# A change to a kernel

A Trainium2 kernel in raw Bass. Each change is traced through the code before it is run; then its result is given, and at the end why.

## The inputs

From the reference program:

~~~python
D_MODEL = 1024
BATCH = 1
SEQ = 128
DEPTH = 2
DEC_BATCH = 1
DEC_SEQ = 512
PAST_LEN = 128
GRID_W = 64
EPS = 1e-6
ROPE_BASE = 10000.0
Q_BLOCK = 128
N_BRANCH = 4
BRANCH_W = D_MODEL // 4
NA_HEADS = 4
NA_HEAD_DIM = 64
NA_KH = 8
NA_KW = 16
MLA_HEADS = 4
MLA_NOPE = 64
MLA_ROPE = 32
MLA_V = 64
MLA_Q_RANK = 384
MLA_KV_RANK = 256
DF_HEADS = 4
DF_HD = 32
DF_V = 64
SSM_HEADS = 4
SSM_P = 64
SSM_GROUPS = 2
SSM_N = 64
SSM_CONV = 3
SSM_CHUNK = 128
SSM_CONV_DIM = SSM_HEADS * SSM_P + 2 * SSM_GROUPS * SSM_N
N_EXPERTS = 16
EXPERT_FF = 1024
CAP_FACTOR = 2
IN_WIDTHS = (NA_HEADS * NA_HEAD_DIM, NA_HEADS * NA_HEAD_DIM, NA_HEADS * NA_HEAD_DIM,
             MLA_Q_RANK, MLA_KV_RANK, MLA_ROPE,
             DF_HEADS * 2 * DF_HD, DF_HEADS * 2 * DF_HD, DF_HEADS * DF_V,
             SSM_HEADS * SSM_P, SSM_HEADS * SSM_P, SSM_GROUPS * SSM_N, SSM_GROUPS * SSM_N, 2 * SSM_HEADS,
             N_BRANCH * D_MODEL)
IN_WIDTH = sum(IN_WIDTHS)
~~~

The reference program's inputs, by name, type and shape:

~~~text
x_prompt: float32 [1, 128, 1024]
x_sample: float32 [1, 512, 1024]
cache_na_k: float32 [1, 2, 128, 4, 64]
cache_na_v: float32 [1, 2, 128, 4, 64]
cache_mla_ckv: float32 [1, 2, 128, 256]
cache_mla_krope: float32 [1, 2, 128, 32]
cache_df_k: float32 [1, 2, 128, 4, 2, 32]
cache_df_v: float32 [1, 2, 128, 4, 64]
state_ssm: float32 [1, 2, 2, 4, 64, 64]
c: float32 [1, 1024]
c_ctx: float32 [1024]
mod_w: float32 [2, 1024, 6144]
mod_b: float32 [2, 6144]
norm1_g: float32 [2, 1024]
norm2_g: float32 [2, 1024]
w_in: float32 [2, 1024, 7080]
na_rel_bias: float32 [2, 4, 15, 31]
mla_q_norm_g: float32 [2, 384]
mla_kv_norm_g: float32 [2, 256]
mla_w_uq: float32 [2, 384, 384]
mla_w_ukv: float32 [2, 256, 512]
df_lambda: float32 [2, 4, 32]
df_subln_g: float32 [2, 64]
ssm_conv_w: float32 [2, 3, 512]
ssm_conv_b: float32 [2, 512]
ssm_dt_bias: float32 [2, 2, 4]
ssm_a_log: float32 [2, 2, 4]
ssm_d: float32 [2, 4]
ssm_norm_g: float32 [2, 256]
w_branch: float32 [2, 4, 256, 1024]
w_out: float32 [2, 1024, 1024]
router_w: float32 [2, 1024, 16]
exp_w_gate: float32 [2, 16, 1024, 1024]
exp_w_up: float32 [2, 16, 1024, 1024]
exp_w_down: float32 [2, 16, 1024, 1024]
final_norm_g: float32 [1024]
~~~

## The kernel

This version passes the check below. Parts that the changes do not touch are left out, as marked.

~~~python
import math
from contextlib import ExitStack, contextmanager
import numpy as np
import concourse.bass as bass
from concourse import mybir
F32 = mybir.dt.float32
F32R = mybir.dt.float32r
ALU = mybir.AluOpType
ACT = mybir.ActivationFunctionType
AXX = mybir.AxisListType.X
P = 128
D = 1024
KD = D // P
SAMPLE, PROMPT, CTX = 512, 128, 128
T = SAMPLE + PROMPT
NT = T // P
KEYS = SAMPLE + CTX + PROMPT
OWN_P = SAMPLE + CTX
DEPTH = 2
GRID_W = 64
ROWS = SAMPLE // GRID_W
EPS = 1e-6
HEADS = 4
# ... lines 24 to 26 left out
SLOTS = CAP_S + CAP_P
QR, KVR, ROPE = 384, 256, 32
# ... lines 29 to 35 left out
class Count:
    def __init__(self, sem):
        self.sem, self.n = sem, 0
    def mark(self, ins):
        self.n += 1
        ins.then_inc(self.sem, 1)
        return self.n
    def link(self, eng, ins):
        self.mark(ins)
        eng.wait_ge(self.sem, self.n)
class Load:
    def __init__(self, sem):
        self.sem, self.n = sem, 0
# ... lines 49 to 58 left out
        def sem(name):
            s = own.enter_context(nc.semaphore(name))
            sems.append(s.num)
            return s
        def sb(name, shape, dt=F32):
            return own.enter_context(nc.sbuf_tensor(name, shape, dt))
        block = ExitStack()
# ... lines 66 to 69 left out
def layer_row(ap, layer):
    names = " ".join(f"d{i}" for i in range(len(ap.shape) - 1))
    first, rest = ("d0", names.split(" ", 1)[1] if " " in names else "")
    return ap[bass.ds(layer, 1)].rearrange(f"l {names} -> (l {first}) {rest}".strip())
def chunk_columns(vec):
    return vec.rearrange("(c p) -> p c", p=P)
C_ID, C_LE, C_GE, C_ROT, C_BLK, C_ONE, C_SLOT, C_WIN = 0, 128, 256, 384, 512, 640, 768, 768 + SLOTS
# ... lines 77 to 81 left out
V_MODB, V_N1, V_N2, V_QG, V_KVG, V_SUB, V_CW, V_CB, V_DTB, V_ALOG, V_SD, V_SG, V_LAM = (
# ... lines 83 to 89 left out
K_NA, K_DF, K_CKV, K_KR, K_N = 0, 2, 4, 6, 7
# ... lines 91 to 99 left out
        g["ps"] = whole.enter_context(nc.psum_tensor("ps", [P, 8, 512], F32))
        g["cst"] = sb("cst", [P, C_END])
        g["x"] = sb("x", [P, KD, T])
        g["h"] = sb("h", [P, KD, T])
        g["vec"] = sb("vec", [P, V_END])
# ... lines 105 to 129 left out
                    tensor(attn, "kt", [P, K_N, KEYS])
                    tensor(attn, "qt", [P, 4, T])
                    tensor(attn, "v", [P, 6, 512])
                    tensor(attn, "cq", [P, 3, T])
# ... lines 134 to 160 left out
IN_RAW, EXPERT_RAW = [P, 2, KD, 2 * P + 4], [P, 4, KD, 512]
FEATURE_UNITS = FEATURE_CHUNKS // 2
def in_unit(i):
    return (i * 2 * P, 2 * P) if i < FEATURE_UNITS else (M_V + (i - FEATURE_UNITS) * IN_RAW[3], IN_RAW[3])
def load_in(sp, io, g, layer, i):
    c, n = in_unit(i)
    sp.dma_start(g["in_raw"][:, i % 2, :, 0:n], layer_row(io["w_mix"], layer).rearrange("(k p) n -> p k n", p=P)[:, :, c:c + n]).then_inc(
# ... lines 168 to 175 left out
def begin(nc, io, g):
    cond, silu, vec = g["cond"], g["silu"], g["vec"]
    with stage(nc) as (block, sem, sb):
# ... lines 179 to 185 left out
        def _(sp):
            sp.dma_start(cond[:], io["cond"]).then_inc(cond_loaded, 16)
            rest.start(sp, g["cst"][:], io["cst"])
            for i in range(MOD_A):
                part.load(sp, i)
            sp.dma_start(vec[:], layer_row(io["vec"], 0)).then_inc(vec_loaded, 16)
            rest.start(sp, g["x"][:], io["x"])
            rest.start(sp, g["fin"][:], io["fin"])
            sp.wait_ge(rest.sem, rest.total)
        @block.scalar
        def _(act):
            act.wait_ge(cond_loaded, 16)
            act.activation(th[:], cond[:], ACT.Tanh, scale=0.5).then_inc(tanh_done, 1)
        @block.tensor
        def _(pe):
            pe.wait_ge(chain.sem, 3)
            for i in range(MOD_A):
                part.products(pe, i)
            pe.wait_ge(rest.sem, 48)
            for i in range(MOD_A):
                part.columns(pe, i)
        @block.vector
        def _(v):
            chain.mark(v.memset(silu[:], 0.0))
            v.wait_ge(tanh_done, 1)
            chain.link(v, v.scalar_tensor_tensor(out=th2[:], in0=th[:], scalar=1.0, in1=cond[:], op0=ALU.add, op1=ALU.mult))
            chain.mark(v.tensor_scalar(silu[:, :, 0:2], th2[:], 0.5, None, ALU.mult))
            for i in range(MOD_A):
                part.copy(v, i)
            v.wait_ge(vec_loaded, 16)
            part.add_bias(v)
            part.gain(v, g["gs1"][:], 8, V_N1)
class Modulation:
    def __init__(self, io, g, layer, name, sem, sb, first, n, width, slots, bank, banks, held=0):
        self.io, self.g, self.layer, self.first, self.n, self.width = io, g, layer, first, n, width
        self.bank, self.banks, self.blocks = bank, banks, width // P
# ... lines 222 to 225 left out
        self.sums_done, self.rows_done, self.cols_done, self.added = (
            sem(name + "_mod_" + k) for k in ("sums_done", "rows_done", "cols_done", "added"))
    def sums(self, i):
        return self.g["ps"][:, self.bank + i % self.banks, 0:P]
    def columns_place(self):
        return self.g["ps"][:, self.bank, 256:256 + 2 * self.blocks * self.n]
    def load(self, sp, i):
        n = len(self.slots)
        if i >= n:
            sp.wait_ge(self.sums_done, i - n + 1)
        src = self.io["mod_w"][bass.ds(self.layer, 1)] if not isinstance(self.layer, int) else self.io["mod_w"][self.layer:self.layer + 1]
        c = self.first * P + i * self.width
        sp.dma_start(self.slots[i % n], src.rearrange("l (k p) n -> p (l k) n", p=P)[:, :, c:c + self.width]).then_inc(
            self.raw_loaded[i % n], 16)
    def products(self, pe, i):
# ... lines 241 to 250 left out
        last.then_inc(self.sums_done, 1)
    def copy(self, v, i):
        v.wait_ge(self.sums_done, i + 1)
# ... lines 254 to 256 left out
    def columns(self, pe, i):
        pe.wait_ge(self.rows_done, i + 1)
        picked = self.g["cst"][:, C_ID:C_ID + P].rearrange("p (q r) -> p q r", q=4)[:, :, 0:2]
# ... lines 260 to 265 left out
    def add_bias(self, v):
        a, z = self.first, self.first + self.blocks * self.n
        v.wait_ge(self.cols_done, self.n)
        v.tensor_tensor(self.g["mod"][:, a:z, :], self.columns_place().rearrange("p (a b) -> p a b", b=2),
                        self.g["vec"][:, V_MODB + a:V_MODB + z].unsqueeze(2).broadcast_to([P, z - a, 2]), ALU.add).then_inc(self.added, 1)
        v.wait_ge(self.added, 1)
    def gain(self, v, out, first, norm_gain):
        v.scalar_tensor_tensor(out=out, in0=self.g["mod"][:, first:first + KD, :], scalar=1.0,
                               in1=self.g["vec"][:, norm_gain:norm_gain + KD].unsqueeze(2).broadcast_to([P, KD, 2]),
# ... lines 275 to 278 left out
QW = T // 4
def norm(nc, g, name, gain, shift, fetch=None, store=None, keep=None, ahead=None):
    ps, x, h, cst = g["ps"], g["x"], g["h"], g["cst"]
    with stage(nc) as (block, sem, sb):
        ms = sb(name + "_ms", [P, QW])
        root = sb(name + "_root", [P, QW])
        rstd = sb(name + "_rstd", [P, QW])
        xn = sb(name + "_xn", [P, 4, T])
        sq_ready, sums_done, ms_ready, root_ready, rstd_ready, spread_done, xn_ready, h_ready = (
            sem(name + s) for s in ("_sq_ready", "_sums_done", "_ms_ready", "_root_ready", "_rstd_ready", "_spread_done", "_xn_ready", "_h_ready"))
        vsq_ready = sem(name + "_vector_sq_ready")
        def quarters(a):
            return a.rearrange("p (q t) -> p q t", q=4)
        sums, spread = ps[:, 4, 0:QW], ps[:, 4:8, 0:QW]
# ... lines 293 to 300 left out
        def _(sp):
            if fetch:
                fetch(sp)
            if ahead:
                for i in range(2, MOD_A):
                    part.load(sp, i)
                sp.dma_start(g["vec"][:], layer_row(io["vec"], next_layer)).then_inc(vec_loaded, 16)
            if keep is not None:
                sp.dma_start(keep, x[:]).then_inc(kept, 16)
                sp.wait_ge(kept, 16)
            if store is not None:
                for k in range(KD):
                    sp.wait_ge(h_ready, k + 1)
                    sp.dma_start(store[:, k], h[:, k]).then_inc(stored, 16)
                sp.wait_ge(stored, 16 * KD)
        @block.scalar
        def _(act):
            for k in range(0, KD, 2):
                act.activation(h[:, k], x[:, k], ACT.Square).then_inc(sq_ready, 1)
            act.wait_ge(ms_ready, 1)
            act.activation(root[:], ms[:], ACT.Sqrt).then_inc(root_ready, 1)
            if shift is not None:
                for k in range(KD):
                    act.wait_ge(xn_ready, k + 1)
                    act.activation(h[:, k, 0:SAMPLE], xn[:, k % 4, 0:SAMPLE], ACT.Identity,
                                   bias=shift[:, k, 0:1], scale=gain[:, k, 0:1]).then_inc(h_ready, 1)
        @block.gpsimd
        def _(pool):
            if shift is not None:
                for k in range(KD):
                    pool.wait_ge(xn_ready, k + 1)
                    pool.tensor_scalar(h[:, k, SAMPLE:T], xn[:, k % 4, SAMPLE:T], gain[:, k, 1:2], shift[:, k, 1:2],
                                       ALU.mult, ALU.add).then_inc(h_prompt_ready, 1)
        @block.tensor
        def _(pe):
            for k in range(KD):
                pe.wait_ge(sq_ready if k % 2 == 0 else vsq_ready, k // 2 + 1)
                for q in range(4):
                    last = pe.matmul(sums[32 * q:32 * q + 32], cst[:, C_ONE:C_ONE + 32], quarters(h[:, k])[:, q],
                                     start=(k == 0), stop=(k == KD - 1))
            last.then_inc(sums_done, 1)
            pe.wait_ge(rstd_ready, 1)
            for q in range(4):
                last = pe.matmul(spread[:, q], cst[32 * q:32 * q + 32, C_ONE:C_ONE + P], rstd[32 * q:32 * q + 32], start=True, stop=True)
            last.then_inc(spread_done, 1)
            if ahead:
                for i in range(MOD_A):
                    part.products(pe, i)
                for i in range(MOD_A):
                    part.columns(pe, i)
        @block.vector
        def _(v):
            for k in range(1, KD, 2):
                v.tensor_tensor(h[:, k], x[:, k], x[:, k], ALU.mult).then_inc(vsq_ready, 1)
            v.wait_ge(sums_done, 1)
            v.tensor_scalar(ms[:], sums, 32.0 * 32.0 / D, 32.0 * 32.0 * EPS, ALU.mult, ALU.add).then_inc(ms_ready, 1)
            v.wait_ge(root_ready, 1)
            v.reciprocal(rstd[:], root[:]).then_inc(rstd_ready, 1)
            v.wait_ge(spread_done, 1)
            for k in range(KD):
                if shift is None:
                    v.scalar_tensor_tensor(out=quarters(h[:, k]), in0=quarters(x[:, k]), scalar=gain[:, k:k + 1], in1=spread,
                                           op0=ALU.mult, op1=ALU.mult).then_inc(h_ready, 1)
                else:
# ... lines 365 to 367 left out
                    v.tensor_tensor(quarters(xn[:, k % 4]), quarters(x[:, k]), spread, ALU.mult).then_inc(xn_ready, 1)
# ... lines 369 to 374 left out
def projections(nc, io, g, layer):
    ps, h = g["ps"], g["h"]
    kt, qt, v_sb, sx, sz = g["kt"], g["qt"], g["v"], g["sx"], g["sz"]
    raw, raw_loaded = g["in_raw"], g["in_raw_loaded"]
    RAW, SPLIT, WV = 2, 2, IN_RAW[3]
    NU = FEATURE_UNITS + 2
    HALF = T // 2
    HALVES = ((0, HALF, 0), (HALF, T, 1))
    def key(c):
        return [(kt[:, c, 0:HALF], 0, HALF, 0), (kt[:, c, HALF:SAMPLE], HALF, SAMPLE, 1), (kt[:, c, OWN_P:KEYS], SAMPLE, T, 1)]
    def conv(c):
        return [(sx[:, c, SX_S:SX_S + HALF], 0, HALF, 0), (sx[:, c, SX_S + HALF:SX_S + SAMPLE], HALF, SAMPLE, 1),
                (sx[:, c, SX_P:SX_P + PROMPT], SAMPLE, T, 1)]
    def plain(buf, c):
        return [(buf[:, c, :], 0, T, 0)]
    places = ([plain(qt, 0), plain(qt, 1), key(K_NA), key(K_NA + 1)] + [plain(g["cq"], c) for c in range(3)]
              + [key(K_CKV), key(K_CKV + 1), key(K_KR), plain(qt, 2), plain(qt, 3), key(K_DF), key(K_DF + 1)]
              + [conv(c) for c in range(4)] + [plain(sz, 0), plain(sz, 1)])
    assert len(places) == FEATURE_CHUNKS
    def width(i):
        return in_unit(i)[1]
    with stage(nc) as (block, sem, sb):
        whi = sb("in_w_hi", [P, SPLIT, KD, WV], F32R)
        wlo = sb("in_w_lo", [P, SPLIT, KD, WV], F32R)
# ... lines 399 to 404 left out
        def _(sp):
            ctx.start(sp, kt[:, :, SAMPLE:OWN_P], layer_row(io["ctx_k"], layer))
            ctx.start(sp, v_sb[:, 4, :], layer_row(io["ctx_v"], layer))
            for i in range(RAW, NU):
                sp.wait_ge(w_lo_ready, i - RAW + 1)
                load_in(sp, io, g, layer, i)
            sp.wait_ge(ctx_loaded, ctx.total)
        @block.tensor
        def _(pe):
# ... lines 414 to 416 left out
            for i in range(FEATURE_CHUNKS):
                s, b = (i // 2) % SPLIT, 2 * (i % 4)
# ... lines 419 to 422 left out
                for k in range(KD):
                    if i == 0:
                        pe.wait_ge(h_lo_ready, k + 1)
                    for a, z, o in HALVES:
                        dst = ps[:, b + o, 0:HALF]
                        pe.matmul(dst, whi[:, s, k, cols], h_hi[:, k, a:z], start=(k == 0), stop=False)
                        pe.matmul(dst, whi[:, s, k, cols], h_lo[:, k, a:z], start=False, stop=False)
                        last = pe.matmul(dst, wlo[:, s, k, cols], h_hi[:, k, a:z], start=False, stop=(k == KD - 1))
                last.then_inc(chunk_done, 1)
            pe.wait_ge(w_lo_ready, NU)
            for t in range(NT):
# ... lines 434 to 437 left out
                for k in range(KD):
                    for o in range(2):
                        s, dst = (FEATURE_UNITS + o) % SPLIT, ps[:, b + o, 0:WV]
                        pe.matmul(dst, h_hi[:, k, toks], whi[:, s, k, :], start=(k == 0), stop=False)
                        pe.matmul(dst, h_hi[:, k, toks], wlo[:, s, k, :], start=False, stop=False)
                        last = pe.matmul(dst, h_lo[:, k, toks], whi[:, s, k, :], start=False, stop=(k == KD - 1))
                last.then_inc(chunk_done, 1)
        def copy_out(eng, odd, copy, done, split):
            for i in range(FEATURE_CHUNKS + NT):
                if i % 2 == odd:
                    eng.wait_ge(chunk_done, i + 1)
                    b = 2 * (i % 4)
                    if i < FEATURE_CHUNKS:
                        for dst, a, z, o in places[i]:
                            if a == 0 and z == T:
                                last = copy(dst.rearrange("p (a b) -> p a b", a=2), ps[:, b:b + 2, 0:HALF])
                            else:
                                last = copy(dst, ps[:, b + o, a - o * HALF:z - o * HALF])
# ... lines 456 to 462 left out
                if i % 2 == 1 and i // 2 + SPLIT < NU:
                    split(i // 2 + SPLIT)
        @block.vector
        def _(v):
            def split_lo(i):
                v.wait_ge(w_hi_ready, i + 1)
                n = width(i)
                v.tensor_tensor(wlo[:, i % SPLIT, :, 0:n], raw[:, i % RAW, :, 0:n],
                                whi[:, i % SPLIT, :, 0:n].bitcast(F32), ALU.subtract).then_inc(w_lo_ready, 1)
            split_lo(0)
            for k in range(KD):
                v.wait_ge(h_hi_ready, k + 1)
                v.tensor_tensor(h_lo[:, k], h[:, k], h_hi[:, k].bitcast(F32), ALU.subtract).then_inc(h_lo_ready, 1)
            split_lo(1)
            copy_out(v, 0, v.tensor_copy, copied_v, split_lo)
        @block.scalar
        def _(act):
            def split_hi(i):
                act.wait_ge(raw_loaded[i % RAW], layer * (16 * NU // RAW) + 16 * (i // RAW + 1))
                if i >= SPLIT:
                    act.wait_ge(chunk_done, 2 * (i - SPLIT + 1))
                n = width(i)
                act.activation(whi[:, i % SPLIT, :, 0:n], raw[:, i % RAW, :, 0:n], ACT.Copy).then_inc(w_hi_ready, 1)
            split_hi(0)
            for k in range(KD):
                act.activation(h_hi[:, k], h[:, k], ACT.Copy).then_inc(h_hi_ready, 1)
            split_hi(1)
            copy_out(act, 1, lambda o, i: act.activation(o, i, ACT.Copy), copied_a, split_hi)
        @block.gpsimd
        def _(pool):
            pool.memset(sx[:, :, 0:1], 0.0)
            pool.memset(sx[:, :, SX_S + SAMPLE:SX_P], 0.0)
            pool.memset(sx[:, :, SXW - 1:SXW], 0.0).then_inc(pads, 1)
def latent_heads(nc, io, g, layer):
    ps, cst, vec, kt, qt, cq = g["ps"], g["cst"], g["vec"], g["kt"], g["qt"], g["cq"]
    qn, qr, kn, mv = g["qn"], g["qr"], g["kn"], g["mv"]
    SPLIT = ((0, SAMPLE, 0), (SAMPLE, T, OWN_P))
    def pair(b, n=T):
        return ps[:, b:b + 2].rearrange("p a b -> p (a b)")[:, 0:n]
# ... lines 502 to 513 stand in the diff
            sem(n) for n in ("up_done", "up_copied", "turned", "rotated"))
        units = []
        for c in range(3):
            dst = qn[:, c, :] if c < 2 else qr[:]
            units.append(([(dst, 0, T)], 3,
                          lambda k, c=c: wuq[:, k, c * P:(c + 1) * P], lambda k, a, z: cq[:, k, a:z], T))
        for c in range(2):
            units.append(([(kn[:, c, :], 0, KEYS)], 2,
                          lambda k, c=c: wukv[:, k, c * P:(c + 1) * P], lambda k, a, z: kt[:, K_CKV + k, a:z], KEYS))
        for t in range(6):
            units.append(([(mv[:, t, :], 0, 256)], 2,
                          lambda k, t=t: kt[:, K_CKV + k, t * P:(t + 1) * P], lambda k, a, z: wukv[:, k, 256 + a:256 + z], 256))
        NU = len(units)
        rots = [kt[:, K_KR, 0:SAMPLE], qt[:, 2, 0:SAMPLE], qt[:, 3, 0:SAMPLE],
# ... lines 528 to 560 stand in the diff
                if r >= 2:
                    pe.wait_ge(rotated, 3 * (r - 2) + 2)
# ... lines 563 to 590 stand in the diff
        @block.vector
        def _(v):
            def rotate(r):
                buf = rots[r]
                v.wait_ge(turned, r + 1)
                if r >= 2:
                    v.wait_ge(rotated, 3 * (r - 2) + 3)
                v.tensor_tensor(xc[:, r % 2], buf, cst[:, C_COS:C_COS + SAMPLE], ALU.mult).then_inc(rotated, 1)
                v.tensor_tensor(xs[:, r % 2], ps[:, 6 + r % 2, :], cst[:, C_SIN:C_SIN + SAMPLE], ALU.mult).then_inc(rotated, 1)
# ... lines 600 to 623 stand in the diff
    def __init__(self, io, g, layer, name, sem, sb, first, bank, th):
        self.io, self.layer, self.first, self.th = io, layer, first, th
        self.h_hi, self.h_lo, self.out = g["h_hi"], g["h_lo"], g["ps"][:, bank, 0:self.HALF]
        self.raw = sb(name + "_gate_raw", [P, 2, self.KH, P])
        self.whi = sb(name + "_gate_w_hi", [P, 3, self.KH, P], F32R)
        self.wlo = sb(name + "_gate_w_lo", [P, 3, self.KH, P], F32R)
        self.raw_loaded = [sem(f"{name}_gate_raw_loaded{i}") for i in range(2)]
        self.stored = [sem(f"{name}_gate_stored{i}") for i in range(3)]
        self.w_hi_ready, self.w_lo_ready, self.first_used, self.half_done, self.tanh_done = (
            sem(name + "_gate_" + n) for n in ("w_hi_ready", "w_lo_ready", "first_used", "half_done", "tanh_done"))
    def load(self, sp, m):
        if m >= 2:
            sp.wait_ge(self.w_lo_ready, m - 1)
        w = layer_row(self.io["w_in"], self.layer)[:, O_GATE:IN_W].rearrange("(k p) n -> p k n", p=P)
        c, kh = self.first + m // 2, m % 2
        sp.dma_start(self.raw[:, m % 2], w[:, kh * self.KH:(kh + 1) * self.KH, c * P:(c + 1) * P]).then_inc(self.raw_loaded[m % 2], 16)
    def store(self, sp, c):
        sp.wait_ge(self.tanh_done, 2 * c + 2)
        sp.dma_start(self.io["gate_rows"][self.first + c], self.th[:, c % 3]).then_inc(self.stored[c % 3], 16)
    def wait_stored(self, sp, n):
        for i in range(3):
            sp.wait_ge(self.stored[i], 16 * len(range(i, n, 3)))
    def split_hi(self, act, m):
        act.wait_ge(self.raw_loaded[m % 2], 16 * (m // 2 + 1))
        if m >= 3:
            c, kh = divmod(m - 3, 2)
            if kh == 0:
                act.wait_ge(self.first_used, c + 1)
            else:
                act.wait_ge(self.half_done, 2 * c + 2)
        act.activation(self.whi[:, m % 3], self.raw[:, m % 2], ACT.Copy).then_inc(self.w_hi_ready, 1)
    def split_lo(self, v, m):
        v.wait_ge(self.w_hi_ready, m + 1)
        v.tensor_tensor(self.wlo[:, m % 3], self.raw[:, m % 2], self.whi[:, m % 3].bitcast(F32), ALU.subtract).then_inc(self.w_lo_ready, 1)
    def half(self, pe, j):
        c, o = divmod(j, 2)
# ... lines 660 to 681 left out
def attention(nc, io, g, layer):
    ps, cst, vec, kt, qt, br = g["ps"], g["cst"], g["vec"], g["kt"], g["qt"], g["br"]
    qn, qr, kn, mv, vv, bias = g["qn"], g["qr"], g["kn"], g["mv"], g["v"], g["bias"]
    NA, MLA, DF = range(3)
    units = []
    def add(branch, hd, t, comp, pair):
        lo, c = 64 * (hd % 2), hd // 2
        if branch == NA:
            parts = [(qt[lo:lo + 64, c, :], kt[lo:lo + 64, K_NA + c, :])]
        elif branch == MLA:
            parts = [(qn[lo:lo + 64, c, :], kn[lo:lo + 64, c, :]),
                     (qr[32 * hd:32 * hd + 32, :], kt[32 * hd:32 * hd + 32, K_KR, :])]
        else:
            d0 = lo + 32 * comp
            parts = [(qt[d0:d0 + 32, 2 + c, :], kt[d0:d0 + 32, K_DF + c, :])]
        vals = mv[:, :, 64 * hd:64 * hd + 64] if branch == MLA else \
            vv[:, :, (256 if branch == DF else 0) + 64 * hd:(256 if branch == DF else 0) + 64 * hd + 64]
        units.append(dict(branch=branch, hd=hd, t=t, comp=comp, parts=parts, vals=vals, pair=pair,
# ... lines 700 to 703 left out
    for branch in (NA, MLA):
        for c in range(HEADS // 2):
# ... lines 706 to 708 left out
    for hd in range(HEADS):
# ... lines 710 to 733 left out
    with stage(nc) as (block, sem, sb):
        biased = kt[:, K_CKV:K_CKV + 2, 0:OWN_P]
        prob, pt = g["x"][:, 0:4], g["x"][:, 4:8]
        gates = Gates(io, g, layer, "attention", sem, sb, 0, gate_bank, g["cq"])
# ... lines 738 to 755 left out
        def _(pe):
# ... lines 757 to 775 left out
            def turn(u):
# ... lines 777 to 779 left out
                for b in range(length(u) // P):
                    last = pe.transpose(ps[:, 4:6].rearrange("p a b -> p (a b)")[:, b * P:(b + 1) * P],
                                        prob[:, u % 4, b * P:(b + 1) * P], cst[:, C_ID:C_ID + P])
# ... lines 783 to 807 left out
        def _(sp):
            gates.load(sp, 0)
            gates.load(sp, 1)
            for c in range(ATTENTION_GATES):
                for m in (2 * c + 2, 2 * c + 3):
                    if m < NG:
                        gates.load(sp, m)
                gates.store(sp, c)
            gates.wait_stored(sp, ATTENTION_GATES)
        @block.scalar
        def _(act):
            act.wait_ge(lam_sum_ready, 1)
            act.activation(le[:], ls[:], ACT.Exp).then_inc(lam_exp_ready, 1)
            def exponent(u):
# ... lines 822 to 829 left out
                act.activation(prob[:, u % 4, 0:n], src, ACT.Exp, bias=nm[:, u % 4:u % 4 + 1],
                               scale=1.0 if x["biased"] else x["scale"],
                               accum_out=rowsum[:, u % 4:u % 4 + 1]).then_inc(exp_done, 1)
            def copy_turned(u):
# ... lines 834 to 838 left out
                act.activation(pt[:, o % 4, 0:n], ps[:, 4:6].rearrange("p a b -> p (a b)")[:, 0:n],
                               ACT.Copy).then_inc(turned_copied, 1)
# ... lines 841 to 854 left out
        def _(v):
            lam = vec[:, V_LAM:V_LAM + 128].rearrange("p (a b d) -> p a b d", a=2, b=2)
            chain.link(v, v.tensor_tensor(lp[:], lam[:, :, 0, :], lam[:, :, 1, :], ALU.mult))
            v.tensor_reduce(ls[:], lp[:], AXX, ALU.add).then_inc(lam_sum_ready, 1)
            v.wait_ge(lam_exp_ready, 1)
            chain.link(v, v.tensor_tensor(ld[:], le[:, 1:2], le[:, 0:1], ALU.subtract))
            chain.link(v, v.tensor_tensor(neglam[:], ld[:], vec[:, V_LI:V_LI + 1], ALU.subtract))
            def add_bias(u):
# ... lines 863 to 868 left out
                chain.mark(v.scalar_tensor_tensor(
                    out=biased[:, u % 2, 0:SAMPLE], in0=src[:, 0:SAMPLE], scalar=x["scale"],
                    in1=bias[:, x["hd"], off:off + ROWS, :].rearrange("p a b -> p (a b)"), op0=ALU.mult, op1=ALU.add))
                v.tensor_scalar(biased[:, u % 2, SAMPLE:n], src[:, SAMPLE:n], x["scale"], None, ALU.mult).then_inc(scores_read, 1)
            def maximum(u):
# ... lines 874 to 882 left out
                chain.link(v, v.tensor_reduce(mx[:, u % 4:u % 4 + 1], src, AXX, ALU.max))
                v.tensor_scalar(nm[:, u % 4:u % 4 + 1], mx[:, u % 4:u % 4 + 1], -1.0 if x["biased"] else -x["scale"],
                                None, ALU.mult).then_inc(neg_max_ready, 1)
            def normalise(u):
# ... lines 887 to 889 left out
                chain.link(v, v.reciprocal(r, rowsum[:, u % 4:u % 4 + 1]))
                if x["comp"] == 1:
                    chain.link(v, v.tensor_tensor(r, r, neglam[:, 0:1], ALU.mult))
# ... lines 893 to 918 left out
def ssm(nc, io, g, layer):
    ps, cst, vec, sx, sz, br = g["ps"], g["cst"], g["vec"], g["sx"], g["sz"], g["br"]
# ... lines 921 to 923 left out
    with stage(nc) as (block, sem, sb):
# ... lines 925 to 966 left out
        EARLY = 3
        def gate_slots(s):
            first = EARLY + 2 * s
            return [j for j in (first, first + 1) if j < NG]
        @block.sync
        def _(sp):
            sp.dma_start(state[:, 0], layer_row(io["state"], layer)).then_inc(state_loaded, 16)
            gates.load(sp, 0)
            gates.load(sp, 1)
            for c in range(NG // 2):
                for m in (2 * c + 2, 2 * c + 3):
                    if m < NG:
                        gates.load(sp, m)
                gates.store(sp, c)
            gates.wait_stored(sp, NG // 2)
            sp.wait_ge(y_added, 2 * NS)
            sp.dma_start(layer_row(io["new_state"], layer), state[:, 1]).then_inc(state_out, 16)
            sp.wait_ge(state_out, 16)
        @block.scalar
        def _(act):
# ... lines 987 to 992 left out
            act.activation(dsq, df, ACT.Square).then_inc(df_sq_ready, 1)
            act.wait_ge(df_ms_ready, 1)
            act.activation(drstd, drstd, ACT.Sqrt).then_inc(df_root_ready, 1)
# ... lines 996 to 1003 left out
            for t in range(NT):
                act.wait_ge(tok_turned, t + 1)
                act.activation(xtok[:, t, :], ps[:, tok_bank(t), 0:384], ACT.Copy).then_inc(tok_copied, 1)
            def repeat(s):
# ... lines 1008 to 1010 left out
                act.activation(arep[:, s % 2], a8[:, t, 4 * dr:4 * dr + 4].unsqueeze(2).broadcast_to([P, 4, P]),
                               ACT.Copy).then_inc(rep_ready, 1)
# ... lines 1013 to 1039 left out
            act.activation(ysq, y, ACT.Square).then_inc(ysq_ready, 1)
            act.wait_ge(yms_ready, 1)
            act.activation(yroot, yms, ACT.Sqrt).then_inc(yroot_ready, 1)
        @block.gpsimd
        def _(pool):
            for s, (dr, t) in enumerate(steps):
                pool.wait_ge(dec_ready, 2 * s + 1)
                if s >= 2:
                    pool.wait_ge(y_done, s - 1)
                for gr in range(2):
                    lo = 64 * gr
                    pool.tensor_tensor(cts[lo:lo + 64, s % 2], e0[lo:lo + 64, s % 3, 2 * gr:2 * gr + 2, :],
                                       xc[lo:lo + 64, 3, pcol(t):pcol(t) + P].unsqueeze(1).broadcast_to([64, 2, P]),
                                       ALU.mult).then_inc(cts_ready, 1)
        @block.tensor
        def _(pe):
# ... lines 1056 to 1093 left out
            def outputs(s):
# ... lines 1095 to 1099 left out
                def dst(hd):
# ... lines 1101 to 1123 left out
        def _(v):
            link = lambda ins: chain.link(v, ins)
# ... lines 1126 to 1128 left out
            for c in range(4):
# ... lines 1130 to 1139 left out
                ins = v.scalar_tensor_tensor(out=xc[:, c], in0=sx[:, c, 2:2 + CW], scalar=w[2], in1=xc[:, c], op0=ALU.mult, op1=ALU.add)
# ... lines 1141 to 1206 left out
            def update(s):
# ... lines 1208 to 1214 left out
                for gr in range(2):
                    lo = 64 * gr
                    for m in range(2):
                        hd = 2 * gr + m
                        st = state[lo:lo + 64, t // 4, dr, m, :]
                        ins = v.scalar_tensor_tensor(out=st, in0=st, scalar=e0[lo:lo + 64, s % 3, hd, lc:lc + 1],
# ... lines 1221 to 1241 left out
            v.tensor_scalar(yms, ps[:, 2:4].rearrange("p a b -> p (a b)")[:, 0:T], 1.0 / 256, EPS, ALU.mult, ALU.add).then_inc(yms_ready, 1)
# ... lines 1243 to 1247 left out
def merge(nc, io, g, layer):
    ps, x, h, mod = g["ps"], g["x"], g["h"], g["mod"]
    RAW, SPLIT, PER, THS, PAIRS = 4, 4, 2, 4, 3
    chunks = [(n, d) for n in range(4) for d in range(KD)]
    NC = len(chunks)
    NU = (NC + KD) // PER
    HALF = T // 2
    HALVES = ((0, HALF, 0), (HALF, T, 1))
    PIECES = ((0, 0, HALF, 0), (0, HALF, SAMPLE, 1), (1, SAMPLE, T, 1))
    def pair(b):
        return ps[:, b:b + 2, 0:HALF]
    def halves(a):
        return a.rearrange("p (a b) -> p a b", a=2)
    with stage(nc) as (block, sem, sb):
# ... lines 1262 to 1271 left out
        after = {EVERY * i + FIRST: i for i in range(part.n)}
# ... lines 1273 to 1290 left out
        def _(sp):
# ... lines 1292 to 1326 left out
            for i in range(2):
                sp.wait_ge(part.sums_done, part.n - 1 + i)
# ... lines 1329 to 1332 left out
        def _(pe):
# ... lines 1334 to 1354 left out
            for d in range(KD):
# ... lines 1356 to 1367 left out
                last.then_inc(out_done, 1)
        @block.scalar
        def _(act):
            def split_hi(c):
                act.wait_ge(raw_loaded[c // PER % RAW], 16 * (c // PER // RAW + 1))
                last = c - SPLIT
                if last >= NC:
                    act.wait_ge(out_done, last - NC + 1)
# ... lines 1376 to 1378 left out
                act.activation(hi, src, ACT.Copy).then_inc(w_hi_ready, 1)
            def mix_split_hi(d):
# ... lines 1381 to 1383 left out
                act.activation(bm_hi[:, mix_slot(d)], mix[:, d], ACT.Copy).then_inc(mix_hi_ready, 1)
            def branch_hi(k):
                act.activation(bm_hi[:, k], h[:, k], ACT.Copy).then_inc(br_hi_ready, 1)
# ... lines 1387 to 1401 left out
        def _(v):
# ... lines 1403 to 1419 left out
            for u, (n, d) in enumerate(chunks):
                v.wait_ge(th_loaded[u % THS], 16 * (u // THS + 1))
                v.wait_ge(proj_done, u + 1)
                dst = mix[:, d] if n == 0 else th[:, u % THS]
# ... lines 1424 to 1438 left out
            for d in range(KD):
                v.wait_ge(out_done, d + 1)
# ... lines 1441 to 1446 left out
def router(nc, io, g, layer):
    ps, cst, h, htok, pos, aff = g["ps"], g["cst"], g["h"], g["htok"], g["pos"], g["aff"]
    with stage(nc) as (block, sem, sb):
# ... lines 1450 to 1468 left out
        def _(sp):
            sp.dma_start(rw[:], layer_row(io["router_w"], layer).rearrange("(k p) n -> p k n", p=P)).then_inc(rw_loaded, 16)
            for u in range(2):
                load_expert(sp, io, g, layer, 0, u // 2, u % 2, u)
            sp.wait_ge(zero_ready, 1)
            for t in range(NT):
                sp.dma_start(io["sum_rows"][t * P:(t + 1) * P, :], zero[:]).then_inc(rows_out, 16)
            for t in range(NT):
                sp.wait_ge(tok_copied, t + 1)
                sp.dma_start(io["tok_rows"][t * P:(t + 1) * P, :], htok[:, t, :]).then_inc(rows_out, 16)
            for u in range(2, EXPERT_RAW[1]):
                load_expert(sp, io, g, layer, 0, u // 2, u % 2, u)
            sp.wait_ge(rows_out, 16 * 2 * NT)
        @block.gpsimd
        def _(pool):
            pool.memset(zero[:], 0.0).then_inc(zero_ready, 1)
# ... lines 1485 to 1513 left out
        def _(act):
            act.wait_ge(arg_ready, 1)
            act.activation(e[:], e[:], ACT.Exp).then_inc(exp_done, 1)
            for t in range(NT):
                act.wait_ge(tok_turned, t + 1)
                act.activation(htok[:, t, :], ps[:, 2 * (t % 2):2 * (t % 2) + 2].rearrange("p a b -> p (a b)"),
                               ACT.Copy).then_inc(tok_copied, 1)
        @block.vector
        def _(v):
            link = lambda ins: chain.link(v, ins)
# ... lines 1524 to 1529 left out
            v.tensor_tensor(e[:], logits, mx[:].unsqueeze(2).broadcast_to([P, NT, NE]), ALU.subtract).then_inc(arg_ready, 1)
# ... lines 1531 to 1533 left out
            v.tensor_tensor(aff[:, :, 0:NE], e[:], rc[:].unsqueeze(2).broadcast_to([P, NT, NE]), ALU.mult).then_inc(aff_ready, 1)
# ... lines 1535 to 1547 left out
class LoopCount:
    def __init__(self, sem, i, per, base=0):
        self.sem, self.i, self.per, self.base, self.n = sem, i, per, base, 0
    def mark(self, ins):
        self.n += 1
        ins.then_inc(self.sem, 1)
    def link(self, eng, ins):
        self.mark(ins)
        eng.wait_ge(self.sem, self.i * self.per + (self.base + self.n))
def choose(nc, io, g):
    ps, cst, htok, pos, aff = g["ps"], g["cst"], g["htok"], g["pos"], g["aff"]
    rows, weight = g["rows"], g["weight"]
    with stage(nc) as (block, sem, sb):
# ... lines 1561 to 1565 left out
        def _(v):
            v.tensor_copy(info[:, :, :, 0], cst[:, C_TOK:C_TOK + NT].unsqueeze(2).broadcast_to([P, NT, NE]))
            v.tensor_copy(info[:, :, :, 3], cst[:, C_TOK:C_TOK + NT].unsqueeze(2).broadcast_to([P, NT, NE]))
            v.tensor_copy(info[:, :, :, 1], aff[:, :, 0:NE]).then_inc(info_ready, 1)
            v.wait_ge(info_ready, 1)
            v.tensor_tensor(info[:, :, :, 2], aff[:, :, 0:NE], info[:, :, :, 1].bitcast(F32), ALU.subtract).then_inc(info_ready, 1)
            for e in range(NE):
                if e >= 4:
                    v.wait_ge(picked, e - 3)
                v.tensor_tensor(pick[:, e % 4], cst[:, C_SLOT:C_SLOT + SLOTS].unsqueeze(1).broadcast_to([P, NT, SLOTS]),
                                pos[:, :, e:e + 1].broadcast_to([P, NT, SLOTS]), ALU.is_equal).then_inc(pick_ready, 1)
            v.wait_ge(picked, NE)
            found = ps[0:SLOTS, 0, 0:4 * NE].rearrange("p (a b) -> p a b", b=4)
            v.tensor_copy(rows[:], found[:, :, 0])
            v.tensor_reduce(weight[:], found[:, :, 1:3], AXX, ALU.add).then_inc(slots_done, 1)
        @block.tensor
        def _(pe):
            pe.wait_ge(info_ready, 2)
            for e in range(NE):
                pe.wait_ge(pick_ready, e + 1)
                for t in range(NT):
                    last = pe.matmul(ps[0:SLOTS, 0, 4 * e:4 * e + 4], pick[:, e % 4, t, :], info[:, t, e, :],
                                     start=(t == 0), stop=(t == NT - 1))
                last.then_inc(picked, 1)
def experts(nc, io, g, layer):
    ps, cst, rows, weight = (g[n] for n in ("ps", "cst", "rows", "weight"))
    RAW, SPLIT, KH = EXPERT_RAW[1], 4, KD // 2
# ... lines 1593 to 1596 left out
    def pair(b, rows_, n):
        return ps[0:rows_, b:b + 2].rearrange("p a b -> p (a b)")[:, 0:n]
# ... lines 1599 to 1604 left out
    with stage(nc) as (block, sem, sb):
# ... lines 1606 to 1667 left out
        def _(pe):
# ... lines 1669 to 1707 left out
            pe.sem_inc(split_free, SPLIT)
# ... lines 1709 to 1715 left out
        def _(act):
            def split_hi(e, q, j, u):
                i = part(j, u)
                act.wait_ge(raw_loaded[i % RAW], layer * (16 * NE * UNITS // RAW) + (q * (16 * 2 * UNITS // RAW) + 16 * (i // RAW + 1)))
                for kh in range(2):
                    act.wait_ge(split_free, halves(e, u) + (kh + 1))
                    act.activation(whi[:, (2 * i + kh) % SPLIT], raw[:, i % RAW, KH * kh:KH * kh + KH], ACT.Copy).then_inc(hi_ready, 1)
            def tokens_hi(nth, j):
                act.wait_ge(xe_turned, nth)
                act.activation(xhi[:, j].rearrange("p (a b) c -> p a (b c)", a=2), turned(4), ACT.Copy).then_inc(xhi_ready, 1)
            def gate(multiplied):
                act.wait_ge(split_free, multiplied + SPLIT)
                act.activation(hid, pair(0, SLOTS, FF), ACT.Tanh, scale=0.5).then_inc(gate_tanh, 1)
            def expert(e, q, j, before_last, last_one):
# ... lines 1730 to 1734 left out
                act.activation(hhi[:].rearrange("p (a b) c -> p a (b c)", a=2), turned(6), ACT.Copy).then_inc(hhi_ready, 1)
# ... lines 1736 to 1743 left out
                act.wait_ge(split_free, halves(e, DOWN0 if last_one else UNITS) + SPLIT)
# ... lines 1745 to 1759 left out
        def _(v):
# ... lines 1761 to 1771 left out
            def gate(nth):
                v.wait_ge(gate_tanh, nth)
                v.scalar_tensor_tensor(out=hid, in0=hid, scalar=1.0, in1=pair(0, SLOTS, FF), op0=ALU.add, op1=ALU.mult).then_inc(gated, 1)
            def expert(e, q, j, before_last, last_one):
                if not last_one:
                    split_lo(e, j, NEXT0)
                v.wait_ge(split_free, halves(e, NEXT0) + SPLIT)
# ... lines 1779 to 1805 left out
def add_experts(nc, io, g, layer):
    ps, cst, x, mod = g["ps"], g["cst"], g["x"], g["mod"]
    with stage(nc) as (block, sem, sb):
# ... lines 1809 to 1812 left out
        def _(sp):
            for t in range(NT):
                sp.dma_start(tok[:, t, :], io["sum_rows"][t * P:(t + 1) * P, :]).then_inc(loaded[t], 16)
        @block.tensor
        def _(pe):
            for t in range(NT):
                pe.wait_ge(loaded[t], 16)
                if t >= 4:
                    pe.wait_ge(x_added, t - 3)
                for k in range(KD):
                    last = pe.transpose(ps[:, 2 * (t % 4) + k // 4, (k % 4) * P:(k % 4 + 1) * P],
                                        tok[:, t, k * P:(k + 1) * P], cst[:, C_ID:C_ID + P])
                last.then_inc(tok_turned, 1)
        @block.vector
        def _(v):
            for t in range(NT):
                grp = int(t == NT - 1)
                v.wait_ge(tok_turned, t + 1)
                for k in range(KD):
                    dst = x[:, k, t * P:(t + 1) * P]
                    last = v.scalar_tensor_tensor(out=dst, in0=ps[:, 2 * (t % 4) + k // 4, (k % 4) * P:(k % 4 + 1) * P],
                                                  scalar=mod[:, 40 + k, grp:grp + 1], in1=dst, op0=ALU.mult, op1=ALU.add)
                last.then_inc(x_added, 1)
def finish(nc, io, g):
    norm(nc, g, "nf", g["fin"], None, store=io["y"])
def constants():
# ... lines 1839 to 1854 left out
    at = np.where(f[:, None] < quarter, (tok // GRID_W)[None, :], (tok % GRID_W)[None, :]).astype(np.float32)
# ... lines 1856 to 1861 left out
def lay_out(a):
    L = DEPTH
# ... lines 1864 to 1901 left out
    bias = np.zeros((L, P, HEADS, 16, GRID_W), rel.dtype)
# ... lines 1903 to 1910 left out
def collect(r):
    y, nk, nv, ns = (np.asarray(r[f"out_{n}"]) for n in OUTS)
    L = DEPTH
# ... lines 1914 to 1925 left out
    io = {n: nc.dram_tensor(f"in_{n}", a.shape, mybir.dt.from_np(a.dtype), kind="ExternalInput").ap() for n, a in arrays.items()}
    for n, shape in OUTS.items():
        io[n] = nc.dram_tensor(f"out_{n}", shape, F32, kind="ExternalOutput").ap()
    for n in ("tok_rows", "sum_rows"):
        io[n] = nc.dram_tensor(n, (T, D), F32).ap()
# ... lines 1931 to 1935 left out
~~~

## The check

Each version is built for the chip and then run in the instruction-level simulator with its race detector on. The run must end, and the outputs must be finite and agree with the reference within bounds. A version can fail by a data race, a semaphore race, a deadlock, NaN or inf, wrong values, a read of memory that it has not written, or a refusal by the build. The simulator fills memory that was never written with NaN and refuses most reads of bytes that still belong to an earlier tile. The race detector takes semaphore waits and drains, with what follows from them, as order. Queue order serves between TensorE's matmuls and transposes, except in the row-tile case below; on another engine it does not order a compute instruction's write after an earlier compute instruction's read, whatever the distance. It also counts as data races, when nothing orders them, two engines on one PSUM bank and 32-partition quadrant, reads included; two matmuls from different row tiles of one tiling mode into one bank and quadrant; and two Pool instructions in which different Q7 cores both read or both write the same 16 partitions, the cores being counted from each operand's start partition. A wait on an engine's compute instruction covers its earlier compute instructions. Most reads of SBUF or PSUM bytes last written under another tensor's name are refused, padding included.

## Change 1, to the kernel above

~~~diff
--- before.py
+++ after.py
@@ -502,12 +502,19 @@
     with stage(nc) as (block, sem, sb):
         wuq = sb("wuq", [P, 3, 384])
         wukv = sb("wukv", [P, 2, 512])
-        sq, rstd = g["x"][:, 0:5], g["x"][:, 5:7]
+        sq = g["x"][:, 0:5]
+        ms, root, rstd = (g["x"][:, i, 0:2 * QW].rearrange("p (n t) -> p n t", n=2) for i in (5, 6, 7))
         xc = sb("rot_cos", [P, 2, SAMPLE])
         xs = sb("rot_sin", [P, 2, SAMPLE])
         up = Load(sem("up_weights_loaded"))
-        sq_ready, sums_done, ms_ready, root_ready, out_done = (
-            sem(n) for n in ("lat_sq_ready", "lat_sums_done", "lat_ms_ready", "lat_root_ready", "prompt_out_done"))
+        sq_ready, sums_done, ms_ready, root_ready, rstd_ready, spread_done, out_done = (
+            sem(n) for n in ("lat_sq_ready", "lat_sums_done", "lat_ms_ready", "lat_root_ready", "lat_rstd_ready", "lat_spread_done",
+                             "prompt_out_done"))
+        QS, QP = SAMPLE // 4, PROMPT // 4
+        def spread(n):
+            return ps[:, 0:4, n * QW:n * QW + QS], ps[:, 0:4, n * QW + QS:(n + 1) * QW]
+        def quarters(a):
+            return a.rearrange("p (q t) -> p q t", q=4)
         normed = Count(sem("lat_normed"))
         bias_loaded, bias_ready = sem("bias_loaded"), sem("bias_ready")
         up_done, up_copied, turned, rotated = (
@@ -528,33 +535,29 @@
                 kt[:, K_DF, 0:SAMPLE], kt[:, K_DF + 1, 0:SAMPLE], qr[:, 0:SAMPLE]]
         @block.sync
         def _(sp):
-            sp.dma_start(g["bias"][:], layer_row(io["bias"], layer)).then_inc(bias_loaded, 16)
             up.start(sp, wuq[:], layer_row(io["w_uq"], layer).rearrange("(k p) n -> p k n", p=P))
             up.start(sp, wukv[:], layer_row(io["w_ukv"], layer).rearrange("(k p) n -> p k n", p=P))
-            sp.wait_ge(normed.sem, 1 + 3 + 1 + 4)
+            sp.dma_start(g["bias"][:], layer_row(io["bias"], layer)).then_inc(bias_loaded, 16)
+            sp.wait_ge(normed.sem, 6 + 4)
             sp.dma_start(layer_row(io["new_k"], layer), kt[:, :, OWN_P:KEYS]).then_inc(out_done, 16)
             sp.dma_start(layer_row(io["new_v"], layer), g["v"][:, 5, :]).then_inc(out_done, 16)
             sp.wait_ge(out_done, 32)
-        @block.gpsimd
-        def _(pool):
-            pool.wait_ge(bias_loaded, 16)
-            flat = g["bias"][:].rearrange("p a b c -> p (a b) c")
-            pool.tensor_tensor(flat, flat, cst[:, C_WIN:C_WIN + GRID_W].unsqueeze(1).broadcast_to([P, HEADS * 16, GRID_W]),
-                               ALU.add).then_inc(bias_ready, 1)
         @block.scalar
         def _(act):
             for c in range(3):
-                act.activation(sq[:, c, :], cq[:, c, :], ACT.Square)
+                last = act.activation(sq[:, c, :], cq[:, c, :], ACT.Square)
+            last.then_inc(sq_ready, 1)
             for c in range(2):
                 for a, z, ka in SPLIT:
                     last = act.activation(sq[:, 3 + c, a:z], kt[:, K_CKV + c, ka:ka + z - a], ACT.Square)
             last.then_inc(sq_ready, 1)
-            act.wait_ge(ms_ready, 2)
-            act.activation(rstd, rstd, ACT.Sqrt).then_inc(root_ready, 1)
+            for n in range(2):
+                act.wait_ge(ms_ready, n + 1)
+                act.activation(root[:, n], ms[:, n], ACT.Sqrt).then_inc(root_ready, 1)
             for i in range(NU):
                 act.wait_ge(up_done, i + 1)
                 for dst, a, z in units[i][0]:
-                    act.activation(dst, pair(2 * (i % 3), z), ACT.Copy).then_inc(up_copied, 1)
+                    act.activation(dst, pair(2 * ((i + 2) % 3), z), ACT.Copy).then_inc(up_copied, 1)
         @block.tensor
         def _(pe):
             def turn_rotary(r):
@@ -563,28 +566,36 @@
                 pe.matmul(ps[:, 6 + r % 2, :], cst[:, C_ROT:C_ROT + P], rots[r], start=True, stop=True).then_inc(turned, 1)
             turn_rotary(0)
             turn_rotary(1)
-            pe.wait_ge(sq_ready, 1)
-            for b, chunks in ((0, (0, 1, 2)), (2, (3, 4))):
-                for a, z, bank in ((0, SAMPLE, b), (SAMPLE, T, b + 1)):
+            for n, chunks in ((0, (0, 1, 2)), (1, (3, 4))):
+                pe.wait_ge(sq_ready, n + 1)
+                for first, width, at in ((0, QS, 0), (SAMPLE, QP, QS)):
                     for c in chunks:
-                        last = pe.matmul(ps[:, bank, 0:z - a], cst[:, C_ONE:C_ONE + P], sq[:, c, a:z],
-                                         start=(c == chunks[0]), stop=(c == chunks[-1]))
-            last.then_inc(sums_done, 1)
-            for r in range(2, len(rots) - 1):
-                turn_rotary(r)
+                        for q in range(4):
+                            last = pe.matmul(ps[32 * q:32 * q + 32, 4 + n, at:at + width], cst[:, C_ONE:C_ONE + 32],
+                                             sq[:, c, first + q * width:first + (q + 1) * width], start=(c == chunks[0]), stop=(c == chunks[-1]))
+                last.then_inc(sums_done, 1)
+            for n in range(2):
+                pe.wait_ge(rstd_ready, n + 1)
+                for q in range(4):
+                    last = pe.matmul(ps[:, q, n * QW:(n + 1) * QW], cst[32 * q:32 * q + 32, C_ONE:C_ONE + P], rstd[32 * q:32 * q + 32, n],
+                                     start=True, stop=True)
+                last.then_inc(spread_done, 1)
             pe.wait_ge(up.sem, 32)
-            pe.wait_ge(normed.sem, 1 + 3)
             for i, (dsts, nk, lhs, rhs, n) in enumerate(units):
-                b = 2 * (i % 3)
-                if i == 3:
-                    pe.wait_ge(normed.sem, 1 + 3 + 1 + 4)
+                b = 2 * ((i + 2) % 3)
+                if i == 1:
+                    pe.wait_ge(normed.sem, 6 + 4)
                 if i >= 3:
                     pe.wait_ge(up_copied, i - 2)
                 for a in range(0, n, 512):
                     z = min(n, a + 512)
                     for k in range(nk):
+                        if i == 0 and a == 0:
+                            pe.wait_ge(normed.sem, 2 * (k + 1))
                         last = pe.matmul(ps[:, b + a // 512, 0:z - a], lhs(k), rhs(k, a, z), start=(k == 0), stop=(k == nk - 1))
                 last.then_inc(up_done, 1)
+                if i < 3:
+                    turn_rotary(2 + i)
                 if i == 4:
                     pe.wait_ge(up_copied, 3)
                     turn_rotary(len(rots) - 1)
@@ -600,24 +611,26 @@
                 v.wait_ge(rotated, 3 * r + 2)
                 v.tensor_tensor(buf, xc[:, r % 2], xs[:, r % 2], ALU.add).then_inc(rotated, 1)
             rotate(0)
-            rotate(1)
-            v.wait_ge(sums_done, 1)
-            v.tensor_scalar(rstd[:, 0, :], pair(0), 1.0 / QR, EPS, ALU.mult, ALU.add).then_inc(ms_ready, 1)
-            v.tensor_scalar(rstd[:, 1, :], pair(2), 1.0 / KVR, EPS, ALU.mult, ALU.add).then_inc(ms_ready, 1)
-            rotate(2)
-            v.wait_ge(root_ready, 1)
-            normed.link(v, v.reciprocal(rstd[:, 0], rstd[:, 0]))
-            for c in range(3):
-                normed.mark(v.scalar_tensor_tensor(out=cq[:, c, :], in0=cq[:, c, :], scalar=vec[:, V_QG + c:V_QG + c + 1],
-                                                   in1=rstd[:, 0, :], op0=ALU.mult, op1=ALU.mult))
-            normed.link(v, v.reciprocal(rstd[:, 1], rstd[:, 1]))
-            for c in range(2):
-                for a, z, ka in SPLIT:
-                    dst = kt[:, K_CKV + c, ka:ka + z - a]
-                    normed.mark(v.scalar_tensor_tensor(out=dst, in0=dst, scalar=vec[:, V_KVG + c:V_KVG + c + 1],
-                                                       in1=rstd[:, 1, a:z], op0=ALU.mult, op1=ALU.mult))
-            for r in range(3, len(rots)):
+            for n, width in ((0, QR), (1, KVR)):
+                v.wait_ge(sums_done, n + 1)
+                v.tensor_scalar(ms[:, n], ps[:, 4 + n, 0:QW], 32.0 * 32.0 / width, 32.0 * 32.0 * EPS, ALU.mult, ALU.add).then_inc(ms_ready, 1)
+            for n in range(2):
+                v.wait_ge(root_ready, n + 1)
+                v.reciprocal(rstd[:, n], root[:, n]).then_inc(rstd_ready, 1)
+            for n, first, chunks in ((0, V_QG, 3), (1, V_KVG, 2)):
+                v.wait_ge(spread_done, n + 1)
+                for c in range(chunks):
+                    for (a, z, ka), r in zip(SPLIT, spread(n)):
+                        dst = cq[:, c, a:z] if n == 0 else kt[:, K_CKV + c, ka:ka + z - a]
+                        normed.mark(v.scalar_tensor_tensor(out=quarters(dst), in0=quarters(dst), scalar=vec[:, first + c:first + c + 1],
+                                                           in1=r, op0=ALU.mult, op1=ALU.mult))
+            for r in range(1, len(rots) - 1):
                 rotate(r)
+            v.wait_ge(bias_loaded, 16)
+            flat = g["bias"][:].rearrange("p a b c -> p (a b) c")
+            v.tensor_tensor(flat, flat, cst[:, C_WIN:C_WIN + GRID_W].unsqueeze(1).broadcast_to([P, HEADS * 16, GRID_W]),
+                            ALU.add).then_inc(bias_ready, 1)
+            rotate(len(rots) - 1)
 class Gates:
     KH = KD // 2
     HALF = T // 2
~~~

### Trace

1. The hunks in order.
- Setup: `sq` is x planes 0-4; `ms`, `root`, `rstd` are views of planes 5, 6, 7, each `[P,2,160]` (QW = 640/4 = 160). New semaphores `rstd_ready`, `spread_done`; helpers `spread(n)` on PSUM banks 0-3 and `quarters`.
- Sync: the bias load moves behind the weight loads; the wait becomes `normed >= 10`. The Pool block with the bias add is removed.
- Scalar: `sq_ready` now reaches 1 and then 2; Sqrt runs per n; unit copies read banks `2*((i+2)%3)`.
- Tensor: sums go to quadrants of banks 4 and 5, spread to banks 0-3, units start at bank 4, and rotary turns 2-4 move into the unit loop.
- Vector: mean squares, reciprocals, normalising from PSUM, rotations 1-4, the bias add, rotation 5.

2. Views. 0:2*QW is 0:320 of a 640-wide plane, so each view is in bounds. `sq` uses planes 0-4 and the three views planes 5-7, so nothing overlaps. All are fp32 views of g["x"] and keep its name.

3. Sums. For n=0, the section at columns 0:128 runs c = 0, 1, 2 with four quadrants inside each c, then the section at columns 128:160 does the same. Does the second section's start flag destroy the first? The Trainium skill's PSUM page says that `first_mm` clears the written bits, not the data, of the bank on the quadrants written. Every chain of the first section has ended by then, so its data stay. Quadrants hold separate groups. n=1 uses bank 5. All these matmuls contract over 128 partitions, so no two row tiles share a bank.

4. Scaling. The sum over 128 ones gives the sum of squares on each of the quadrant's 32 rows. `32.0 * 32.0 / width` makes rstd 1/32 of the wanted value, and the spread matmul sums 32 equal rows, which restores it. Quadrant q holds sample tokens 128q..128q+127 and prompt tokens 32q..32q+31. `spread(n)` cuts at QS=128, giving `[P,4,128]` and `[P,4,32]`, which match `quarters(dst)` for widths 512 and 128. The values agree.

5. Waits up to rstd. Vector waits `sums_done` n+1 and reads bank 4+n. While it reads bank 4, TensorE may be writing bank 5, which is another bank. `act.wait_ge(ms_ready, n + 1)` orders ms before Sqrt; `root_ready` n+1 orders root before the reciprocal; `rstd_ready` n+1 orders rstd before the spread.

6. Spread writes. For n=0, q=0..3 write columns 0:160 of banks 0..3; for n=1, q=0..3 write columns 160:320 of the same banks. Do row tiles meet in one bank? Row tile q always goes to bank q, so no. But each write covers all 128 partitions, that is all four quadrants of its bank.

7. Who reads those banks, and when? Vector issues both reciprocals, raising `rstd_ready` to 1 and 2, then `v.wait_ge(spread_done, n + 1)` with n=0, meaning `spread_done >= 1`. The line `last.then_inc(spread_done, 1)` stands inside the n loop, so value 1 arrives once the n=0 matmuls have finished. Vector then reads `in1=r`, which is `ps[:, 0:4, 0:128]` and then `ps[:, 0:4, 128:160]`, for c=0..2: six instructions on banks 0-3.

8. Is the n=1 spread ordered against those six reads? TensorE's only wait before it is `pe.wait_ge(rstd_ready, 2)`. That increment comes from the second reciprocal, which stands before the first normalising read on Vector. So TensorE may write columns 160:320 of banks 0-3 while Vector reads columns 0:160 of the same banks. The reads do not wait for `spread_done` 2, and the writes do not wait for `normed`. No semaphore closes this in either direction.

9. Do disjoint columns save it? The Trainium skill's PSUM page says that a TensorE write and a VectorE read on one bank and quadrant collide even at disjoint columns, and to guard by bank and quadrant rather than by address. The check counts the same thing as a data race. Nor does timing help: the second reciprocal directly follows the first, so the n=1 matmuls come close behind the n=0 ones, just as Vector begins reading.

10. Unit banks. Unit 0 writes banks 4 and 5 after `normed >= 2`, which follows both mean-square reads. Unit 1 writes banks 0 and 1 after `normed >= 10`, so every spread read is over; unit 2, on banks 2 and 3, stands behind the same wait. For unit 0, k=0..2 need `normed` 2, 4, 6, two marks per chunk of cq. That count is right.

11. Rotary. Turns 0 and 1 come early. Turn 2 needs `rotated >= 2`, given by rotate(0). Turn 3 follows unit 1 and needs 5, given by rotate(1), which follows the normalising; turn 4 needs 8, from rotate(2), whose turn 2 was issued after unit 0. Turn 5 needs 11, from rotate(3), at i=4 after `up_copied` 3. Vector does rotations 1-4 before the bias add, and rotate(5) waits for turn 5. There is no cycle.

12. Bias. Vector waits `bias_loaded` 16 before adding in place, and DMA does not touch the buffer again here. With the Pool block gone, its wait on `bias_loaded` has moved with the work. In-place writes to cq and kt follow the squares through the chain `sq_ready`, `sums_done`, `ms_ready`, `root_ready`, `rstd_ready`, `spread_done`. The prompt output waits for all ten marks.

13. Forecast. The values, counts and waits otherwise hold. The one fault is the second spread written into banks 0-3 beside Vector's reads of the first. It lacks an order on every schedule, so the race detector should report a PSUM bank conflict.

Verdict before the run: it fails with a data race (chance of passing: 4 in 100).

### Result

The version failed with a data race.

~~~text
PsumBankConflict: PSUM bank conflict (core 0): PE WRITE(ps) and the earlier DVE READ(ps) both use PSUM bank 0, partitions 0-31, and nothing orders them: the earlier instruction is DVE instruction #85 and engine PE is only synchronized with DVE instructions through #79.
Prior Instruction I-2170 : DVE TensorScalarPtr out=[dt.float32@cq_set+1792:[[1920, 128], [1, 128]]] in=[dt.float32@cq_set+1792:[[1920, 128], [1, 128]], dt.float32@vec_set+66:[[236, 128], [1, 1]], dt.float32@ps_set+128:[[4096, 128], [512, 4], [1, 32]]] op0=AluOpType.mult reverse0=False op1=AluOpType.mult reverse1=False apply_transpose=False is_tensor_scalar_addr=False is_scalar_tensor_tensor=True is_tensor_tensor_scan=False negate_second_output=False  update:S[lat_normed]++1
Current Instruction I-2085 :  PE Matmult wait:S[lat_rstd_ready]>=2 out=[dt.float32@ps_set+160:[[4096, 128], [1, 160]]] in=[dt.float32@x_set+4640:[[5120, 32], [1, 160]], dt.float32@cst_set+640:[[1943, 32], [1, 128]]] start_tensor_calc=True stop_tensor_calc=True tile_size=(32, 128) tile_position=(0, 0) 
~~~

## Trying a fix

Step 8's fault: DVE #85 reads bank 0 from `ps_set+128`, the prompt part of spread n=0, while PE I-2085 writes column 160; `lat_rstd_ready`>=2 covers only #79. Repair must order both spreads before the reads; raising Vector's wait does it without delaying TensorE.

~~~diff
--- before.py
+++ after.py
@@ -619,5 +619,5 @@
                 v.reciprocal(rstd[:, n], root[:, n]).then_inc(rstd_ready, 1)
             for n, first, chunks in ((0, V_QG, 3), (1, V_KVG, 2)):
-                v.wait_ge(spread_done, n + 1)
+                v.wait_ge(spread_done, 2)
                 for c in range(chunks):
                     for (a, z, ka), r in zip(SPLIT, spread(n)):
~~~

`spread_done` reaches 2 only after all eight spread matmuls, so no normalising read of banks 0-3 can meet a spread write. Both reciprocals precede the wait on Vector and TensorE needs nothing from `normed` before its second increment, so no cycle arises. Unit 0 uses banks 4 and 5, and unit 1 waits for `normed` 10. The remaining risk is a second fault, hidden so far, in the unit loop or in lines left out. Chance of passing: 90 in 100.

The patched version passed the check.

The pass confirms that both spreads now come before every normalising read; the patched version was not run on a chip. The patch cures the fault and gives up Vector's normalising of n=0 beside the n=1 spread. "without delaying TensorE" holds for the spread matmuls alone: unit 0 waits for `normed` 2, which now follows `spread_done` 2. "Repair must order both spreads before the reads" is too strict: a TensorE wait for `normed` 6 before the n=1 spread would order the n=0 reads before it instead; that is untested.

## Why change 1 failed

The deciding rule is in the Trainium skill's PSUM page and in the check alike: a TensorE write and a VectorE read on one bank and quadrant need an order, even at disjoint columns. By that page an overlap on the chip raises `PSUM_COLLISION` and can return wrong data. Before the change, Vector read its sums only after `sums_done` 1, raised after all the sums.

The trace in hindsight. Steps 7 to 9 decided it, and they hold. Recounted: 3 chunks times 2 pieces gives six marks, 2 times 2 gives four, ten in all; turn 5 needs 3*3+2 = 11; units 0, 1 and 2 write banks from 4, 0 and 2. The pass of the patched version supports what steps 3, 4 and 10 to 12 concluded, under the simulator only. Step 4 takes the `C_ONE` columns of `cst` as ones; the lines that fill them are left out.

To carry over. When a loop of TensorE writes signals per pass and the passes share PSUM banks, check that a wait, on the reader's side or on TensorE's, orders the reads of pass n against the writes of pass n+1, by bank and quadrant and not by column.
